# A change to a kernel

A Trainium2 kernel in Tile. Each change is traced through the code before it is run; then its result is given, and at the end why.

## The inputs

From the reference program:

~~~python
D_MODEL = 1024
BATCH = 1
SEQ = 128
DEPTH = 1
DEC_BATCH = 1
DEC_SEQ = 512
PAST_LEN = 128
GRID_W = 64
HEAD_DIM = 64
H_A = 8
H_B = 8
KV_B = 2
G_B = H_B // KV_B
W_A = H_A * HEAD_DIM
W_B = H_B * HEAD_DIM
KV_W_B = KV_B * HEAD_DIM
MIX_WIDTH = W_A + W_B
IN_WIDTH = 3 * W_A + W_B + 2 * KV_W_B
NA_ROWS = 8
NA_COLS = 16
SWA_WINDOW = 128
BLOCK = 128
D_FF = 2816
ROPE_THETA = 10000.0
EPS = 1e-6
NEG_INF = -1e30
kernel_name = 'hybrid_natten_swa_diffusion_step'
_first_inputs = setup_inputs
_narrow_inputs = setup_inputs
~~~

The reference program's inputs, by name, type and shape:

~~~text
x_prompt: float32 [1, 128, 1024]
x_sample: float32 [1, 512, 1024]
cache_a_k: float32 [1, 1, 128, 8, 64]
cache_a_v: float32 [1, 1, 128, 8, 64]
cache_b_k: float32 [1, 1, 128, 2, 64]
cache_b_v: float32 [1, 1, 128, 2, 64]
c: float32 [1, 1024]
c_ctx: float32 [1024]
w_mod: float32 [1, 1024, 6144]
b_mod: float32 [1, 6144]
g_mix_pre: float32 [1, 1024]
g_mix_post: float32 [1, 1024]
g_ffn_pre: float32 [1, 1024]
g_ffn_post: float32 [1, 1024]
w_in: float32 [1, 1024, 2304]
rpb_a: float32 [1, 8, 15, 31]
sink_b: float32 [1, 2, 4]
g_grp_a: float32 [1, 512]
g_grp_b: float32 [1, 512]
w_out: float32 [1, 1024, 1024]
w_up: float32 [1, 1024, 5632]
conv_w: float32 [1, 3, 5632]
conv_b: float32 [1, 5632]
w_down: float32 [1, 2816, 1024]
~~~

## The kernel

This version passes the check below. Parts that the changes do not touch are left out, as marked.

~~~python
from contextlib import ExitStack
import concourse.bass as bass
import concourse.tile as tile
from concourse import mybir
from concourse._compat import with_exitstack
from concourse.masks import make_identity
F32 = mybir.dt.float32
F32R = mybir.dt.float32r
ACTF = mybir.ActivationFunctionType
ALU = mybir.AluOpType
AX = mybir.AxisListType
D = 1024
KD = 8
# ... lines 14 to 16 left out
NF = 22
# ... lines 18 to 29 left out
):
# ... lines 31 to 50 left out
    ws_ = ctx.enter_context(tc.tile_pool(name="ws", bufs=1))
    wr_ = ctx.enter_context(tc.tile_pool(name="wr", bufs=2))
    pp_ = ctx.enter_context(tc.tile_pool(name="p", bufs=8))
    fp_ = ctx.enter_context(tc.tile_pool(name="fp", bufs=2))
    qp_ = ctx.enter_context(tc.tile_pool(name="q", bufs=2))
    pt_ = ctx.enter_context(tc.tile_pool(name="pt", bufs=6))
    sm_ = ctx.enter_context(tc.tile_pool(name="sm", bufs=24))
    dr_ = ctx.enter_context(tc.tile_pool(name="dr", bufs=1, space=bass.MemoryType.DRAM))
    psx = ctx.enter_context(ExitStack())
    psg = psx.enter_context(tc.tile_pool(name="psg", bufs=2, space=bass.MemoryType.PSUM))
    pss = psx.enter_context(tc.tile_pool(name="pss", bufs=2, space=bass.MemoryType.PSUM))
    pst = psx.enter_context(tc.tile_pool(name="pst", bufs=2, space=bass.MemoryType.PSUM))
    pso = psx.enter_context(tc.tile_pool(name="pso", bufs=2, space=bass.MemoryType.PSUM))
    def const(shape, name, dt=F32):
        return cp_.tile(shape, dt, tag=name, name=name)
# ... lines 66 to 75 stand in the diff
        return fp_.tile(shape, dt, tag="fp", name=name)
    def QT(shape, name, dt=F32):
        return qp_.tile(shape, dt, tag="q", name=name)
    def PT(shape, name, dt=F32):
        return pt_.tile(shape, dt, tag="pt", name=name)
    def SM(shape, name):
        return sm_.tile(shape, F32, tag="sm", name=name)
    PSB = {"g": psg, "s": pss, "t": pst, "o": pso}
    def PS(kind, name):
        return PSB[kind].tile([128, 512], F32, tag=kind, name=name)
    def f(ap):
        return ap.bitcast(F32)
    def act(out, in_, func=ACTF.Copy, **kw):
        return nc.scalar.activation(out=out, in_=in_, func=func, **kw)
    def tt(out, a, b, op, eng=None):
        return (eng or nc.vector).tensor_tensor(out=out, in0=a, in1=b, op=op)
    def ts(out, a, s1, s2, op0, op1=None, eng=None):
        e = eng or nc.vector
        if op1 is None:
# ... lines 95 to 98 left out
    def split(hi, lo, src):
        act(hi, src)
        tt(lo, src, f(hi), ALU.subtract)
    def mm(out, l, r, start, stop, **kw):
        return nc.tensor.matmul(out, l, r, start=start, stop=stop, skip_group_check=True, **kw)
    def mm3(out, lh, ll, rh, rl, start, stop):
        mm(out, lh, rh, start, False)
        mm(out, lh, rl, False, False)
        mm(out, ll, rh, False, stop)
# ... lines 108 to 111 left out
    cpad = const([128, KD, 32], "cpad")
    G1 = const([128, KD, 2], "G1")
    S1 = const([128, KD, 2], "S1")
    G2 = const([128, KD, 2], "G2")
    S2 = const([128, KD, 2], "S2")
# ... lines 117 to 126 left out
    def rstd(ss, n, name):
        v = SM([128, 1], name + "v")
        ts(v, ss, 1.0 / n, EPS, ALU.mult, ALU.add, eng=nc.gpsimd)
        r = SM([128, 1], name + "r")
        tt(r, v, nhalf, ALU.pow, eng=nc.gpsimd)
# ... lines 132 to 142 left out
    rp = FP([8, 15, 31], "rp")
    rows1 = FP([128, 128], "rows1")
    xp_ = [PT([128, 2, D], f"xs{t}") for t in range(3)]
# ... lines 146 to 162 left out
    def load_rows(n):
        for _ in range(n):
            src, dst = rows.pop(0)
# ... lines 166 to 173 left out
    rpx_ = PT([8, 2, 15, PW], "rpx")
# ... lines 175 to 179 left out
    scr = dr_.tile([2, 16, 120, PW], F32, name="scr")
    ftab = dr_.tile([2, 16, 120 * 32], F32, name="ftab")
# ... lines 182 to 187 left out
    def load_wm(k):
        t = wm[k] = U([128, 2, KD, 128], f"wm{k}")
        for i in range(2):
            o = i * D + k * 128
            nc.sync.dma_start(out=t[:, i], in_=wmod[:, o:o + 128].rearrange("(k p) f -> p k f", p=128))
    def load_vw(st):
        w = WS([128, 2, 512], "vw")
# ... lines 195 to 205 left out
    def load_ftab():
        for v in range(2):
            sv = scr[v, 0]
            nc.sync.dma_start(
                out=ftab[v].rearrange("q (a k) -> q a k", k=32),
                in_=bass.AP(tensor=sv.tensor, offset=sv.offset + 15, ap=[[120 * PW - 1, 16], [PW, 120], [1, 32]]),
            )
    traw = {}
    def load_traw(h):
        traw[h] = t = PB([128, 2, 256], f"traw{h}")
# ... lines 216 to 239 left out
    hH = [U([128, 4, T], "hH0", F32R), None]
    hL = [U([128, 4, T], "hL0", F32R), None]
    xnT = [U([128, 4, T], f"xnT{i}") for i in range(2)]
    def x_norm(t):
        junk = wr_.tile([128, D], F32R, tag="wh", name="junk")
        ss = SM([128, 1], "ssx")
        act(junk, xt[t], ACTF.Square, accum_out=ss)
        r = rstd(ss, D, "rx")
        ts(xt[t], xt[t], r, None, ALU.mult)
    def x_trans(t, kbs=(0, 1)):
        for kb in kbs:
            ps = PS("st"[kb], "pxs")
            for i in range(4):
                k = kb * 4 + i
                nc.tensor.transpose(ps[:, i * 128:i * 128 + 128], xt[t][:, k * 128:k * 128 + 128], ident)
            dst = xnT[kb][:, :, t * 128:t * 128 + 128]
            src = ps.rearrange("p (k t) -> p k t", k=4)
            if kb:
# ... lines 258 to 261 left out
    for t in range(1, 5):
# ... lines 263 to 265 left out
        if t == 2:
            ps = PS("o", "psr1")
            nc.tensor.transpose(ps[:, 0:16], rows1[0:16, :], ident[0:16, 0:16])
            nc.vector.tensor_copy(T1[:, 0:16], ps[:, 0:16])
            for t_, o in ((0, W_CC), (1, W_C)):
                act(cpad[:, :, t_], T1[:, o:o + 8], ACTF.Silu)
        x_trans(t - 1)
    def rows_mod():
        ps = PS("o", "psr1")
        nc.tensor.transpose(ps[:, 0:72], rows1[0:72, :], ident[0:72, 0:72])
        nc.vector.tensor_copy(T1[:, 16:72], ps[:, 16:72])
    def rows_late():
        ps = PS("o", "psr1")
        nc.tensor.transpose(ps[:, 0:32], rows1[96:128, :], ident[96:128, 96:128])
        nc.vector.tensor_copy(T1[:, 72:104], ps[:, 0:32])
        for o, n in ((W_GF, 8), (W_GMP, 16)):
            ts(T1[:, o:o + n], T1[:, o:o + n], D ** 0.5, None, ALU.mult, eng=nc.gpsimd)
        ts(nsink, sink, -1.0, None, ALU.mult, eng=nc.gpsimd)
    class Stream:
        def __init__(self, srcs):
            self.srcs, self.w, self.s, self.nl, self.ns, self.nt = srcs, {}, {}, 0, 0, 0
        def load(self):
            if self.nl < len(self.srcs):
                w = self.w[self.nl] = WS([128, KD, 128], "wst", 1 if self.nl == 0 else 0)
                for o, n, f0 in self.srcs[self.nl]:
                    nc.sync.dma_start(
                        out=w[:, :, o:o + n], in_=win[:, f0:f0 + n].rearrange("(k p) f -> p k f", p=128))
                self.nl += 1
        def split(self):
            if self.ns < len(self.srcs):
                wh = wr_.tile([128, KD, 128], F32R, tag="wh", name="wh")
                wl = wr_.tile([128, KD, 128], F32R, tag="wl", name="wl")
                w = self.w.pop(self.ns)
                act(wh, w)
                if self.ns:
                    tt(wl, w, f(wh), ALU.subtract, eng=nc.vector if self.ns < 3 else nc.gpsimd)
                else:
                    for s_, e in ((slice(0, 4), nc.vector), (slice(4, 8), nc.gpsimd)):
                        tt(wl[:, s_], w[:, s_], f(wh[:, s_]), ALU.subtract, eng=e)
                self.s[self.ns] = (wh, wl)
                self.ns += 1
                if self.ns > 1:
                    self.load()
        def take(self):
            self.nt += 1
            return self.s.pop(self.nt - 1)
# ... lines 312 to 315 left out
    def ada_mm(ps_, chunks, c0, n):
        for k in range(KD):
            g = k % 4
            nc.tensor.matmul(
                ps_[32 * g:32 * g + 32, c0:c0 + n], cpad[:, k, :], chunks(k),
                start=(k < 4), stop=(k >= 4), tile_position=(0, 32 * g), skip_group_check=True,
            )
    hx = PT([128, 2, KD, 128], "hx", F32R)
    hxH, hxL = hx[:, 0], hx[:, 1]
    def hh(k, lo, s):
        return (hL if lo else hH)[k // 4][:, k % 4, s]
    pv_ = [None] * 5
    vwt = {}
    VS = [slice(512, 640), None, slice(64, 192), slice(192, 320), slice(320, 448)]
    VO = (0, 2, 3, 4, 1)
    mps = {}
    def ada_a(k, i):
        if i == 0:
            mps[k] = PS("o", "psada")
        ada_mm(mps[k], lambda j: wm[k][:, i, j, :], 128 * i, 128)
        if i == 1:
            m = PB([128, 512], "m_sb")
            act(m[:, 0:256], mps[k][:, 0:256])
            mps[k] = m
    def ada_c(k):
        ps_ = PS("s", "pscol")
        m = mps[k]
        for i in range(2):
            nc.tensor.matmul(ps_[:, 2 * i:2 * i + 2], m[:, i * 128:i * 128 + 128], sel[:, 0:2], start=True, stop=True)
        bb = lambda i: T1[:, W_MODT + 8 * i + k:W_MODT + 8 * i + k + 1].to_broadcast([128, 2])
        tt(S1[:, k, :], ps_[:, 0:2], bb(0), ALU.add)
        tmp = SM([128, 2], "gtmp")
        tt(tmp, ps_[:, 2:4], bb(1), ALU.add)
        ts(G1[:, k, :], tmp, 1.0, T1[:, W_GM + k:W_GM + k + 1], ALU.add, ALU.mult)
    def vw_split(st):
        wh = wr_.tile([128, 2, 512], F32R, tag="wh", name="vwh")
        wl = wr_.tile([128, 2, 512], F32R, tag="wl", name="vwl")
        for j in (slice(0, 1), slice(1, 2)) if st == 0 else (slice(0, 2),):
            act(wh[:, j], vw[st][:, j])
            tt(wl[:, j], vw[st][:, j], f(wh[:, j]), ALU.subtract, eng=nc.gpsimd)
        vwt[st] = (wh, wl)
    def hidden(k):
        kb, kk = k // 4, k % 4
        if k == 4:
            hH[1] = U([128, 4, T], "hH1", F32R)
            hL[1] = U([128, 4, T], "hL1", F32R)
        hf = QT([128, T], "hf")
        for c_, t_ in ((slice(512, 640), 0), (slice(0, 512), 1)):
            g_, s_ = G1[:, k, t_:t_ + 1], S1[:, k, t_:t_ + 1]
            act(hH[kb][:, kk, c_], xnT[kb][:, kk, c_], ACTF.Identity, scale=g_, bias=s_)
            ts(hf[:, c_], xnT[kb][:, kk, c_], g_, s_, ALU.mult, ALU.add)
        tt(hL[kb][:, kk, :], hf, f(hH[kb][:, kk, :]), ALU.subtract)
        for hx, hs in ((hxH, hH[kb]), (hxL, hL[kb])):
            nc.gpsimd.tensor_copy(hx[:, k, 0:64], f(hs[:, kk, 448:512]))
            nc.gpsimd.tensor_copy(hx[:, k, 64:128], f(hs[:, kk, 0:64]))
    def va_mm(t, k):
        wh, wl = vwt[k // 2]
        l_ = (hxH[:, k, :], hxL[:, k, :]) if t == 1 else (hh(k, 0, VS[t]), hh(k, 1, VS[t]))
        mm3(pv_[t], l_[0], l_[1], wh[:, k % 2, :], wl[:, k % 2, :], k == 0, k == KD - 1)
    CC = {}
    def load_cc(p):
        cc = CC[p] = FP([128, 3, 128], "cc")
# ... lines 378 to 391 left out
    for t, kd in zip(VO, "ggost"):
        pv_[t] = PS(kd, "psv")
    for k in range(KD - 1):
        for j, t in enumerate(VO):
            va_mm(t, k)
            if j == 1:
                ada_c(k + 1)
                hidden(k + 1)
                if k == 6:
                    stream.split()
# ... lines 402 to 423 left out
    def tab_ops(h, perm_engs):
        if h % 2 == 0:
            tp = PT([128, 2, 896], f"tab{h}")
# ... lines 427 to 429 left out
        def perm(n, o, v, j0, nj, p0, p1):
            def run():
                b_ = traw[h][p0:p1, v, :]
                src = bass.AP(tensor=b_.tensor, offset=b_.offset + 7 * 32 + j0 * 8,
                              ap=[list(b_.ap[0]), [8, nj], [-32, 8], [1, 8]])
                dst = tb[p0:p1, o:o + nj * 64].rearrange("p (j r c) -> p j r c", r=8, c=8)
                e = perm_engs[n % len(perm_engs)]
                act(dst, src) if e is nc.scalar else e.tensor_copy(dst, src)
# ... lines 438 to 447 left out
    def wtile(src, f0):
        w = WS([128, KD, 128], "wst")
        nc.sync.dma_start(out=w, in_=src[:, f0:f0 + 128].rearrange("(k p) f -> p k f", p=128))
        wh = wr_.tile([128, KD, 128], F32R, tag="wh", name="wh")
        wl = wr_.tile([128, KD, 128], F32R, tag="wl", name="wl")
        split(wh, wl, w)
        return wh, wl
    def splits(*parts):
        for h_, l_, s_ in parts:
            act(h_, s_)
        for h_, l_, s_ in parts:
            tt(l_, s_, f(h_), ALU.subtract)
# ... lines 460 to 464 left out
    def tgemm(w, ch):
        wh, wl = w
        ps_ = PS("g", "psg")
        s_ = slice(ch * 320, ch * 320 + 320)
        sd = side_gen(ps_[:, 320:450], m128)
        yield next(sd, 0.0)
        for k in range(KD):
            mm3(ps_[:, 0:320], wh[:, k, :], wl[:, k, :], hh(k, 0, s_), hh(k, 1, s_), k == 0, k == KD - 1)
            if k == 1:
                flush()
            if ch and k == 3 and stream.nt > 1:
                stream.split()
            yield 0.41 + (next(sd, 0.0) if k in (2, 7) else 0.0)
        pend.append(lambda: next(sd, 0.0))
        return ps_
    RW = [slice(0, 64), slice(64, 128)]
# ... lines 481 to 485 left out
    def k_ctx(kt, src, step, cnt):
# ... lines 487 to 489 left out
        split(dst(0), dst(1), src.unsqueeze(1).to_broadcast([128, cnt, 128]))
    def prompt_k_out(kp, dst):
        pt = PS("t", "pst")
        nc.tensor.transpose(pt[:, 0:128], kp, ident)
        ko = FP([128, 128], "ko")
# ... lines 495 to 497 left out
    def qk_gen(p):
        q = QT([128, 2, T], f"q{p}", F32R)
        if p:
            load_cc(p)
        cc = CC.pop(p)
        w = stream.take()
        ps0 = yield from tgemm(w, 0)
        pend.append(lambda: split(q[:, 0, 0:320], q[:, 1, 0:320], ps0[:, 0:320]))
        ps1 = yield from tgemm(w, 1)
        pend.append(lambda: split(q[:, 0, 320:640], q[:, 1, 320:640], ps1[:, 0:320]))
# ... lines 508 to 515 left out
        pt = PS("t", "pst")
# ... lines 517 to 527 left out
    def soft1(ps_, W, tab, hd=None):
# ... lines 529 to 559 left out
    def o_put(o, N, dH, dL, view, t0, n, ss, then=None):
# ... lines 561 to 574 left out
        ps_ = PS("o", "psst")
# ... lines 576 to 641 left out
    def prompt_job(qkt, ko, V, dst, n, ss, sk, then=None):
        t_ = []
        def job():
            q, kt = qkt()
            hv = [PS("s", "psS") for _ in range(2)]
            scores(hv, q, slice(512, 640), kt, ko, 128)
# ... lines 648 to 653 left out
            if sk is not None:
                tt(nm, nm, nsink[:, sk:sk + 5:4], ALU.min)
            pb = PB([128, 512], "P")
# ... lines 657 to 660 left out
            if sk is not None:
                es = SM([128, 2], "es2")
                tt(es, nm, sink[:, sk:sk + 5:4], ALU.add)
                act(es, es, ACTF.Exp)
            yield
            if sk is not None:
                tt(sm, sm, es, ALU.add)
# ... lines 668 to 672 left out
            pst_ = PS("t", "psT")
# ... lines 674 to 676 left out
            t = PB([128, 2, 256], "pt", F32R)
            t_.append(t)
            act(t[:, 0, :], pst_[:, 0:256])
            yield
            tt(t[:, 1, :], pst_[:, 0:256], f(t[:, 0, :]), ALU.subtract)
            yield
        def fin():
            t = t_[0]
            ob = PS("o", "psO")
            for e in range(2):
                cs_ = slice(e * 128, e * 128 + 128)
                pv_mm(ob, [(cs_, V(e), t[:, 0, cs_], t[:, 1, cs_])])
            yield 0.0
            o = PB([128, 512], "o32")
# ... lines 691 to 695 left out
    def stat(ss, dst):
        v = SM([128, 5], "stv")
        ts(v, ss, 1.0 / 512, EPS, ALU.mult, ALU.add, eng=nc.gpsimd)
        tt(dst, v, nhalf.to_broadcast([128, 5]), ALU.pow, eng=nc.gpsimd)
    m128 = T2[:, 0:128]
    sides = []
    def side_load(i=1):
        if sides and sides[0][1] is None:
            cb = sides[0][0]
            w = sides[0][1] = WS([128, KD, 128], "wms", i)
            nc.sync.dma_start(
                out=w, in_=wmod[:, cb * 128:cb * 128 + 128].rearrange("(k p) f -> p k f", p=128))
    def side_gen(ps_, m_, ahead=True):
        if not sides:
            return
        cb, w = sides.pop(0)
        what, k = cb // 8, cb % 8
        ada_mm(ps_, lambda k_: w[:, k_, :], 0, 128)
        yield 0.5
        act(m_, ps_[:, 0:128])
# ... lines 716 to 718 left out
        nc.tensor.matmul(ps_[:, 128:130], m_, sel[:, 0:2], start=True, stop=True, skip_group_check=True)
        yield 0.11
        bb = T1[:, W_MODT + cb:W_MODT + cb + 1].to_broadcast([128, 2])
        if what == 3:
            tt(S2[:, k, :], ps_[:, 128:130], bb, ALU.add)
        else:
            tmp = SM([128, 2], "gtmp")
            tt(tmp, ps_[:, 128:130], bb, ALU.add)
            if what == 4:
                ts(G2[:, k, :], tmp, 1.0, T1[:, W_GF + k:W_GF + k + 1], ALU.add, ALU.mult)
            else:
                gc = (W_GMP if what == 2 else W_GFP) + k
                ts((G1 if what == 2 else S1)[:, k, :], tmp, T1[:, gc:gc + 1], None, ALU.mult)
# ... lines 732 to 734 left out
    def fill_run(us, last=None):
        carry[0] += us
        while fill and carry[0] > 0:
            try:
                d = next(fill[0][1])
                if d is None:
                    break
                carry[0] -= d
            except StopIteration:
                name = fill.pop(0)[0]
                if last is not None and name == last:
# ... lines 746 to 748 left out
    class Pipe:
        p2 = p1 = cur = (None, None)
        fins = []
        def step(self):
            for x in list(self.fins):
                d = next(x[0], None)
                if d is None:
# ... lines 756 to 758 left out
        def slot(self, pre, nxt, fin, us):
            j2, f2 = self.p2
            j1 = self.p1[0]
# ... lines 762 to 782 left out
            for fn in bg[:4]:
                bg.pop(0)()
            fill_run(us / 2)
            self.p2, self.p1, self.cur = self.p1, self.cur, (nxt, fin)
# ... lines 787 to 790 left out
    def put_vb(t, src):
        d = (vb1 if t < 3 else vb2)[:, t % 3, :, :].rearrange("p h (s d) -> p h s d", s=2)
        split(d[:, :, 0, :], d[:, :, 1, :], src.rearrange("p (h d) -> p h d", h=2))
    def rope(src, o, n, dH, dL):
        mask = [i ^ 16 for i in range(32)]
        rx = FP([128, 2, 320], "rx")
# ... lines 797 to 800 left out
        tt(x_, x_, sh, ALU.add)
        js = slice(o // 64, (o + n) // 64)
        split(jview(dH)[:, js], jview(dL)[:, js], x_.rearrange("p (j r c) -> p j r c", r=8, c=8))
    def kb_gen():
        nonlocal kvU, kbt, vb1, vb2, cs
        cs_t = PT([128, 1664], "cs")
# ... lines 807 to 809 left out
        kvU = U([128, 2576], "kvU", F32R)
        kbt = kvU[:, 0:1792].rearrange("p (e c) -> p e c", e=2)
        vb1 = kvU[:, 1792:2560].rearrange("p (t h d) -> p t h d", t=3, h=2)
        kx = FP([128, 640], "kx")
# ... lines 814 to 821 left out
        p1 = yield from tgemm(w, 1)
        vb2 = U([128, 3, 2, 128], "vb2", F32R)
        pt = PS("t", "pstb")
        nc.tensor.transpose(pt[:, 0:128], ccb[:, 0], ident)
        def last():
            rope(p1[:, 0:192], 320, 192, dH, dL)
            split(kbt[:, 0, 768:896], kbt[:, 1, 768:896], p1[:, 192:320])
            nc.vector.tensor_copy(kbp, p1[:, 192:320])
# ... lines 830 to 833 left out
    def vb_gen():
        w = stream.take()
        vbT = FP([128, T], "vbT")
        vv = jview(vbT[:, 0:512])
        p0 = yield from tgemm(w, 0)
        pend.append(lambda: act(vv[:, 0:5], p0[:, 0:320].rearrange("p (j r c) -> p j r c", j=5, r=8)))
        p1 = yield from tgemm(w, 1)
        def a():
            act(vv[:, 5:8], p1[:, 0:192].rearrange("p (j r c) -> p j r c", j=3, r=8))
            act(vbT[:, 512:640], p1[:, 192:320])
            pend.append(b)
        def b():
            pt = PS("t", "pstb")
# ... lines 847 to 849 left out
        def c_(pt):
            for t in range(4):
                put_vb(1 + t, pt[:, t * 128:t * 128 + 128])
            pt2 = PS("t", "pstb")
            nc.tensor.transpose(pt2[:, 0:128], vbT[:, 512:640], ident)
            pend.append(lambda: d_(pt2))
        def d_(pt2):
            put_vb(0, pt2[:, 0:128])
            vbo = FP([128, 128], "vbo")
# ... lines 859 to 862 left out
    def qb_gen(g):
        q = QB[g] = QT([128, 2, T], f"qb{g}", F32R)
# ... lines 865 to 868 left out
        p1 = yield from tgemm(w, 1)
        def last():
            rope(p1[:, 0:192], 320, 192, dH, dL)
            split(q[:, 0, 512:640], q[:, 1, 512:640], p1[:, 192:320])
# ... lines 873 to 876 left out
    def window_jobs(g):
        pts = [None, None]
        def tile_job(t):
            q = QB[g]
            ks, W = KB[t]
            ps2 = [PS("s", "psS") for _ in range(2)]
            scores(ps2, q, slice(128 * t, 128 * t + 128), kbt, ks, W)
# ... lines 884 to 889 left out
            pst2 = [PS("t", "psT") for _ in range(2)]
            for kv in range(2):
                for n, c0 in enumerate(TW[t]):
                    if c0 is not None:
# ... lines 894 to 896 left out
            if t == 0:
                for kv in range(2):
                    al = U if g == 3 and kv else PT
# ... lines 900 to 906 left out
            for kv in range(2):
                for a, b in rs:
                    lH, lL = (x[:, 4 * t + a:4 * t + b, :] for x in pts[kv])
                    tt(lL, pc[kv][:, a:b, :], f(lH), ALU.subtract)
            yield
        def fin():
            o = PB([128, 512], "o32")
            for kv in range(2):
                ob = PS("o", "psO")
                B = lambda a, b, n: tuple(x[:, a:b:n, :] for x in pts[kv])
                pv_mm(ob, [
                    (slice(0, 512), vbt(5, kv), *B(0, 16, 4)),
                    (slice(0, 256), vbt(1, kv), *B(2, 6, 3)),
                    (slice(0, 384), vbt(2, kv), *B(3, 10, 3)),
                    (slice(128, 512), vbt(3, kv), *B(7, 14, 3)),
                    (slice(256, 512), vbt(4, kv), *B(11, 15, 3)),
# ... lines 923 to 929 left out
    def load_wo(grp, half, i, pool=None, ws=None):
        if pool is None:
            t = U([128, 2, 2, 512], "wo", F32R)
            H, L = t[:, 0], t[:, 1]
        else:
            H, L = (pool.tile([128, 2, 512], F32R, tag=g_, name="wo" + g_) for g_ in ("wh", "wl"))
        fs = slice(half * 512, half * 512 + 512)
        raw = []
        def load():
            w = WS([128, 2, 512], "wo", ws)
            raw.append(w)
# ... lines 941 to 949 left out
        def put(j, lo):
            kk = 2 * i + j
            gcol = T1[:, (W_GB if grp else W_GA) + kk:(W_GB if grp else W_GA) + kk + 1]
            if lo:
                stt(L[:, j], raw[0][:, j], gcol, f(H[:, j]), ALU.mult, ALU.subtract)
            else:
                act(H[:, j], raw[0][:, j], scale=gcol)
        return (H, L), [load] + [lambda j=j, lo=lo: put(j, lo) for j in range(2) for lo in range(2)]
# ... lines 958 to 960 left out
    Y = {}
    drained = []
    wa = {}
    def wa_gen(half):
        yield 0.0
        for t in range(5):
            if half == 0 and t % 2 == 0:
                while t == 4 and not drained:
                    yield None
                y2 = PT([128, 2, D], f"Y{t}")
                Y[t], Y[t + 1] = y2[:, 0], y2[:, 1]
            ps_ = PS("g", "psya")
            sl = slice(t * 128, t * 128 + 128)
            for k in range(4):
                mm3(ps_, oa[0][:, k, sl], oa[1][:, k, sl], *(x[:, k % 2] for x in wa[half, k // 2]), k == 0, k == 3)
# ... lines 976 to 978 left out
            pend.append(lambda t=t, ps_=ps_: act(Y[t][:, half * 512:half * 512 + 512], ps_, scale=rA[:, t:t + 1]))
    Vt = [U([128, 5, 4, 2, 64], f"V{i}", F32R) for i in range(2)]
    def v_put(t):
# ... lines 982 to 984 left out
        if t == 0:
            vo = FP([128, 512], "vo")
# ... lines 987 to 992 left out
    stream.split()
# ... lines 994 to 1008 left out
    oa = [U([128, 4, T], f"oa{i}", F32R) for i in range(2)]
    ob_ = []
    def pre_natten(p):
        def run():
# ... lines 1013 to 1019 left out
            else:
                fill.append(("kb", kb_gen()))
# ... lines 1022 to 1024 left out
    def pre_window(g):
        def run():
            fill_run(1e9)
            for _ in range(4 if g == 0 else 1):
                flush()
            if g == 0:
                ob_.extend(U([128, 4, T], f"ob{i}", F32R) for i in range(2))
            if g == 2:
                wa[0, 0], ops = load_wo(0, 0, 0, wr_, 0)
                bg.extend(ops)
            if g == 3:
                wa[0, 1], ops = load_wo(0, 0, 1, wr_, 0)
# ... lines 1037 to 1045 left out
    slots = []
# ... lines 1047 to 1062 left out
                pre = lambda: stat(ssA, rA)
            slots.append((pre, job, fin, us))
            pre = None
        slots.append((None, *prompt_job(
            lambda g=g: (QB[g], kbt), 768, lambda kv: vbt(0, kv),
            lambda g=g: [o[:, g, 0:128] for o in ob_], g, ssB, g), us))
    for sl in slots:
        pipe.slot(*sl)
    for n in range(9):
        if n == 3:
            drained.append(1)
        pipe.slot(None, None, None, 2.0)
    fill.append(("wa1", wa_gen(1)))
# ... lines 1076 to 1086 stand in the diff
                        cols[:, half * 4 + i, t_:t_ + 1].to_broadcast([128, 128]), ident)
                o_ = gt[:, t_, half * 512:half * 512 + 512]
                if half:
                    act(o_, ps_)
                else:
                    nc.vector.tensor_copy(o_, ps_)
        return gt[:, 0], gt[:, 1]
    gg1 = load_gate(G1, "gga")
    wb = {}
    for half in range(2):
        for i in range(2):
            wb[half, i], ops = load_wo(1, half, i)
            run_ops(ops)
    h2H = [U([128, 4, 644], f"h2H{i}", F32R) for i in range(2)]
    h2L = [U([128, 4, 644], f"h2L{i}", F32R) for i in range(2)]
    PADS = (128, 641, 642, 643)
    for h_ in h2H + h2L:
        for o in PADS:
            nc.vector.memset(f(h_[:, :, o:o + 1]), 0.0)
    TO = [0, 129, 257, 385, 513]
# ... lines 1107 to 1112 stand in the diff
        srcs = (conv_w[0, 0], conv_w[0, 1]) if i == 0 else (conv_w[0, 2], conv_b[0])
        for j in range(2):
            nc.sync.dma_start(out=rows[j * 44:j * 44 + 44, :], in_=srcs[j].rearrange("(a b) -> a b", b=128))
        ps = PS("s", "psr2")
        nc.tensor.transpose(ps[:, 0:88], rows[0:88, :], ident[0:88, 0:88])
        nc.vector.tensor_copy(T2[:, i * 88:i * 88 + 88], ps[:, 0:88])
    xrp = [PT([128, 2, D], "xr") for _ in range(2)] + [None]
    xr = {}
    def load_x(t):
        if xrp[t // 2] is None:
            xrp[t // 2] = PT([128, 2, D], "xr")
        xr[t] = xrp[t // 2][:, t % 2, :]
        nc.sync.dma_start(out=xr[t], in_=(xp if t == 0 else xs[(t - 1) * 128:t * 128, :]))
    def rsq(a, b, name):
        v = SM([128, 1], name + "v")
        ts(v, a, b, D * EPS, ALU.add, ALU.add, eng=nc.gpsimd)
        r = SM([128, 1], name + "r")
        tt(r, v, nhalf, ALU.pow, eng=nc.gpsimd)
        return r
    ss2, xns = {}, {}
    HV = [slice(0, 512), slice(512, 1024)]
    pj = {}
    def p_mm(t, half):
        sl = slice(t * 128, t * 128 + 128)
        ps_ = pj[t, half] = PS("gso"[(2 * t + half) % 3], "psyb")
        for k in range(4):
            mm3(ps_, ob_[0][:, k, sl], ob_[1][:, k, sl], *(x[:, k % 2] for x in wb[half, k // 2]), k == 0, k == 3)
    def p_y(t, half):
        if half == 0:
            ss2[t] = SM([128, 2], "ssy")
        yh = Y[t][:, HV[half]]
        stt(yh, pj.pop((t, half)), rB[:, t:t + 1], yh, ALU.mult, ALU.add)
    def p_sq(t, half):
        jk = PB([128, 512], "jk")
        act(jk, Y[t][:, HV[half]], ACTF.Square, accum_out=ss2[t][:, half:half + 1])
    def p_z(t, half):
        yh = Y[t][:, HV[half]]
        tt(yh, yh, gg1[0 if t == 0 else 1][:, HV[half]], ALU.mult, eng=(nc.vector if half else nc.gpsimd))
    def p_r(t):
        ry[t] = rsq(ss2[t][:, 0:1], ss2[t][:, 1:2], "ry")
    def p_x(t):
        stt(Y[t], Y[t], ry[t], xr[t], ALU.mult, ALU.add)
    def p_sx(t):
# ... lines 1156 to 1161 stand in the diff
    ry = {}
    FG = []
    def p_T(t):
        for kb in range(2):
            pt = PS("t", "psh2")
            if t > 2:
                hf = FG[kb][:, :, TO[t]:TO[t] + 128]
            else:
                hf = PB([128, 512], "h2f").rearrange("p (k t) -> p k t", k=4)
            hfs[t, kb] = pt, hf
            for kk in range(4):
                k = kb * 4 + kk
                nc.tensor.transpose(pt[:, kk * 128:kk * 128 + 128], xns[t][:, k * 128:k * 128 + 128], ident)
    def p_h(t, kb, kks, dve=False):
        pt, hf = hfs[t, kb]
        ty = 0 if t == 0 else 1
        for kk in kks:
            k = kb * 4 + kk
            ks = slice(kk * 128, kk * 128 + 128)
            if dve:
                ts(hf[:, kk], pt[:, ks], G2[:, k, ty:ty + 1], S2[:, k, ty:ty + 1], ALU.mult, ALU.add)
            else:
                act(hf[:, kk], pt[:, ks], ACTF.Identity, scale=G2[:, k, ty:ty + 1], bias=S2[:, k, ty:ty + 1])
    def p_s(t, kb, lo):
        hv = hfs[t, kb][1]
        h_, l_ = (x[kb][:, :, TO[t]:TO[t] + 128] for x in (h2H, h2L))
        if lo:
            tt(l_, hv, f(h_), ALU.subtract)
        else:
            act(h_, hv)
    def p_e(t):
        h0, h1 = (hfs[t, kb][1] for kb in range(2))
# ... lines 1194 to 1206 stand in the diff
        p_h(t, 1, (0, 1))
        p_s(t, 1, 0)
    wu, wraw = {}, {}
    def up_w(fi, gv, early=False, part=0):
        f0 = (gv * NF + fi) * 128
        if early and part == 0:
            wraw[fi, gv] = WS([128, KD, 128], "wst")
            nc.sync.dma_start(out=wraw[fi, gv], in_=wup[:, f0:f0 + 128].rearrange("(k p) f -> p k f", p=128))
        elif early:
            if part == 1:
                u = PT([128, 2, KD, 128], "wu", F32R)
                wu[fi, gv] = u[:, 0], u[:, 1]
            h_, l_ = wu[fi, gv]
            if part == 1:
                act(h_, wraw[fi, gv])
            else:
                tt(l_, wraw[fi, gv], f(h_), ALU.subtract)
        else:
            wu[fi, gv] = wtile(wup, f0)
    up = {}
    raw = {}
    def up_mm(fi, gv, ch, bank=None):
        wh, wl = wu[fi, gv]
        cs_ = (C1, C2)[ch]
        if bank is None:
            bank = PS("g" if (fi, gv, ch) == (1, 1, 0) else "gsot"[(2 * fi + gv) % 4], "psu")[:, 0:HC]
        up[fi, gv, ch] = bank
        for k in range(KD):
            mm3(bank, wh[:, k, :], wl[:, k, :], h2H[k // 4][:, k % 4, cs_], h2L[k // 4][:, k % 4, cs_],
                k == 0, k == KD - 1)
    def up_ev(fi, gv, ch):
        if (fi, gv) not in raw:
            if fi == 0:
                raw[fi, gv] = FP([128, 644], "raw")
            else:
                if gv == 0:
                    raw["q"] = QT([128, 2, 644], "raw1")
                raw[fi, gv] = raw["q"][:, gv]
        act(raw[fi, gv][:, (C1, C2)[ch]], up.pop((fi, gv, ch)))
    cvs = {}
    def conv_a(fi, gv, src):
        fo = gv * NF + fi
        if fi not in cvs:
            cvs[fi] = QT([128, 2, 642], "cv")
        act(cvs[fi][:, gv], src[:, 0:642], ACTF.Identity, scale=T2[:, 44 + fo:45 + fo], bias=T2[:, 132 + fo:133 + fo])
    def conv_d(fi, gv, src):
        fo = gv * NF + fi
        o_ = cvs[fi][:, gv]
        stt(o_[:, 1:642], src[:, 0:641], T2[:, fo:fo + 1], o_[:, 1:642], ALU.mult, ALU.add)
        stt(o_[:, 0:641], src[:, 1:642], T2[:, 88 + fo:89 + fo], o_[:, 0:641], ALU.mult, ALU.add)
    def silu(fi):
        act(cvs[fi][:, 0], cvs[fi][:, 0], ACTF.Silu)
    def gate_mul(fi):
        cv = cvs.pop(fi)
        tt(cv[:, 0], cv[:, 0], cv[:, 1], ALU.mult)
        nc.sync.dma_start(out=aD[fi], in_=cv[:, 0])
    for t in range(4):
        load_x(t)
    for gv in range(2):
# ... lines 1266 to 1270 left out
    def side_next():
        for x in sides:
            if x[1] is None:
                x[1] = WS([128, KD, 128], "wms")
# ... lines 1275 to 1278 left out
    def tick():
        tn[0] += 1
        for g_ in list(act_sides):
            if next(g_, None) is None:
                act_sides.remove(g_)
        if sides and len(act_sides) < 2 and tn[0] > 7:
            g_ = side_gen(PS("gso"[len(sides) % 3], "psada"), PB([128, 128], "m2"), False)
            act_sides.append(g_)
            next(g_)
# ... lines 1288 to 1290 left out
    def p_hs(t):
        p_h(t, 0, range(4))
        p_h(t, 1, (2, 3), True)
        p_s(t, 0, 0)
        p_s(t, 0, 1)
    p_mm(0, 0)
    p_y(0, 0)
    p_sq(0, 0)
    p_z(0, 0)
    for t in range(5):
        p_mm(t, 1)
        if t == 4:
# ... lines 1303 to 1310 stand in the diff
            if t > 2:
                tick()
        p_y(t, 1)
# ... lines 1314 to 1319 stand in the diff
            p_hl1(t - 2)
        p_x(t)
        if t == 4:
            break
        tick()
        if t > 2:
            tick()
        if 1 < t < 4:
            p_s(t - 2, 1, 1)
            p_e(t - 2)
        p_mm(t + 1, 0)
        p_y(t + 1, 0)
# ... lines 1332 to 1347 left out
            load_x(4)
    up_w(1, 0, True, 1)
    up_w(1, 0, True, 2)
    p_sx(4)
    tick()
    up_mm(0, 1, 0)
    tick()
    p_T(3)
    p_n(4)
    up_w(1, 1, True, 1)
    p_hs(3)
    tick()
# ... lines 1360 to 1369 stand in the diff
    p_hl1(4)
    p_s(4, 1, 1)
    up_ev(0, 1, 0)
    up_mm(1, 1, 0)
    p_e(4)
    up_ev(1, 0, 0)
    up_ev(1, 1, 0)
    psx.close()
# ... lines 1378 to 1432 stand in the diff
    J = [(0, 191), (191, HC)]
# ... lines 1434 to 1443 stand in the diff
    B11, B21, B22 = (h2H[0], h2L[0], C1), (h2H[1], h2L[1], C1), (h2H[1], h2L[1], C2)
    T1_, T2_, T3_, T4_ = (*TF, C2), (*TF, C1), (*TG, C2), (*TG, C1)
# ... lines 1446 to 1556 stand in the diff
            act(jk, pd[t], ACTF.Square, accum_out=ssd[half][t])
            if half == 0:
                if t % 4 == 0:
                    y0t.append(PT([128, 4, 512], f"y0{t // 4}"))
                tt(y0t[t // 4][:, t % 4], pd[t], g_, ALU.mult)
                return
            r = rsq(ssd[0][t], ssd[1][t], "rd")
            yb = PB([128, 512], "yb")
            tt(yb, pd[t], g_, ALU.mult)
            dst = yp if t == 0 else ys[(t - 1) * 128:t * 128, :]
            for h_, y_ in enumerate((y0t[t // 4][:, t % 4], yb)):
                stt(Y[t][:, HV[h_]], y_, r, Y[t][:, HV[h_]], ALU.mult, ALU.add)
                nc.sync.dma_start(out=dst[:, HV[h_]], in_=Y[t][:, HV[h_]])
        wk = []
        for kk in range(11):
            w = WS([128, 2, 512], "wd")
            nc.sync.dma_start(
                out=w, in_=wdn[kk * 256:kk * 256 + 256, fs].rearrange("(k p) f -> p k f", p=128))
            wh = wr_.tile([128, 2, 512], F32R, tag="wh", name="wdh")
# ... lines 1576 to 1590 stand in the diff
                for j in range(2):
                    down(t, wk[kk], 2 * kk + j, j)
            fin(t)
def _consts():
    import numpy as np
    pos = np.zeros((2, 512), np.float32)
    n = 0
    for j in range(8):
        for r in range(8):
            for cc in range(8):
                pos[0, n] = r
                pos[1, n] = j * 8 + cc
# ... lines 1603 to 1628 left out
def kernel(**inputs):
# ... lines 1630 to 1637 left out
    for name in _INS + _CONST:
        a = _np.ascontiguousarray(consts[name] if name in consts else inputs[name])
        arrays[f"in_{name}_dram"] = a
        args.append(nc.dram_tensor(f"in_{name}_dram", a.shape, _mybir.dt.from_np(a.dtype), kind="ExternalInput").ap())
    for i, (shape, dtype) in enumerate(_OUTS):
        dt = _mybir.dt.from_np(_np.dtype(dtype))
        args.append(nc.dram_tensor(f"out_{i}_dram", shape, dt, kind="ExternalOutput").ap())
# ... lines 1645 to 1648 left out
~~~

## The check

Each version is built for the chip and then run in the instruction-level simulator with its race detector on. The run must end, and the outputs must be finite and agree with the reference within bounds. A version can fail by a data race, a semaphore race, a deadlock, NaN or inf, wrong values, a read of memory that it has not written, or a refusal by the build. The simulator fills memory that was never written with NaN and refuses most reads of bytes that still belong to an earlier tile. Tile gives a tile its slot at its first write; tiles of one tag take their slots in the order in which the code first writes them, while other ready work may be reordered; a deadlock over slots is found when the kernel is built. The race detector takes semaphore waits and drains, with what follows from them, as order. Queue order serves between TensorE's matmuls and transposes, except in the row-tile case below; on another engine it does not order a compute instruction's write after an earlier compute instruction's read, whatever the distance. It also counts as data races, when nothing orders them, two engines on one PSUM bank and 32-partition quadrant, reads included; two matmuls from different row tiles of one tiling mode into one bank and quadrant; and two Pool instructions in which different Q7 cores both read or both write the same 16 partitions, the cores being counted from each operand's start partition. A wait on an engine's compute instruction covers its earlier compute instructions. Most reads of SBUF or PSUM bytes last written under another tensor's name are refused, padding included.

## Change 1, to the kernel above

~~~diff
--- before.py
+++ after.py
@@ -66,10 +66,10 @@
     def U(shape, name, dt=F32):
         return up_.tile(shape, dt, tag="u", name=name)
     wsn = [0]
-    def WS(shape, name, i=None):
+    def WS(shape, name, i=None, dt=F32):
         if i is None:
             i = wsn[0] = 1 - wsn[0]
-        return ws_.tile(shape, F32, tag=f"ws{i}", name=name)
+        return ws_.tile(shape, dt, tag=f"ws{i}", name=name)
     def PB(shape, name, dt=F32):
         return pp_.tile(shape, dt, tag="p", name=name)
     def FP(shape, name, dt=F32):
@@ -1076,11 +1076,11 @@
     fill_run(1e9)
     flush()
     stat(ssB, rB)
-    def load_gate(cols, name):
+    def load_gate(cols, name, bank=None):
         gt = PT([128, 2, D], name)
         for t_ in range(2):
             for half in range(2):
-                ps_ = PS("s", "psgt") if name == "gga" else pmm.tile([128, 512], F32, tag="m", name="psgt")
+                ps_ = PS("s", "psgt") if bank is None else bank[:, half * 512:half * 512 + 512]
                 for i in range(4):
                     nc.tensor.transpose(
                         ps_[:, i * 128:i * 128 + 128],
@@ -1107,6 +1107,7 @@
     HC = 322
     C1, C2 = slice(0, HC), slice(HC, 2 * HC)
     hD = dr_.tile([2, 128, 4, 644], F32, name="hD")
+    yD = dr_.tile([5, 128, D], F32, name="yD")
     aD = dr_.tile([NF, 128, 642], F32, name="aD")
     for i in range(2):
         rows = PB([128, 128], "rows2")
@@ -1156,6 +1157,7 @@
         xns[t] = QT([128, D], "xn")
         act(xns[t], Y[t], ACTF.Square, accum_out=ss2[t][:, 0:1])
         ry[t] = rsq(ss2[t][:, 0:1], zero, "rx1")
+        nc.gpsimd.dma_start(out=yD[t], in_=Y[t])
     def p_n(t):
         ts(xns[t], Y[t], ry[t], None, ALU.mult)
     hfs = {}
@@ -1194,13 +1196,13 @@
         tt(h1, h1, h0, ALU.subtract, eng=nc.gpsimd)
         if t < 3:
             for kb, h_ in enumerate((h0, h1)):
-                nc.sync.dma_start(out=hD[kb, :, :, TO[t]:TO[t] + 128], in_=h_)
+                nc.gpsimd.dma_start(out=hD[kb, :, :, TO[t]:TO[t] + 128], in_=h_)
     def fg_load():
         for kb in range(2):
             t_ = U([128, 4, 644], f"fg{kb}")
             FG.append(t_)
-            for o in PADS:
-                nc.gpsimd.memset(t_[:, :, o:o + 1], 0.0)
+            for o, n in ((128, 1), (641, 3)):
+                nc.gpsimd.memset(t_[:, :, o:o + n], 0.0)
             for a, b in ((0, 128), (129, 385)):
                 nc.sync.dma_start(out=t_[:, :, a:b], in_=hD[kb, :, :, a:b])
     def p_hl1(t):
@@ -1303,8 +1305,6 @@
             for gv in range(2):
                 up_w(1, gv, True)
             p_s(2, 1, 1)
-            p_e(2)
-            fg_load()
             up_mm(0, 0, 0)
         if t < 4:
             tick()
@@ -1314,6 +1314,9 @@
         p_sq(t, 1)
         p_z(t, 1)
         p_r(t)
+        if t == 4:
+            p_e(2)
+            fg_load()
         if t > 0:
             p_n(t - 1)
         if 1 < t < 4:
@@ -1360,10 +1363,10 @@
     p_hl1(3)
     up_w(1, 1, True, 2)
     p_s(3, 1, 1)
-    p_e(3)
     up_mm(1, 0, 0)
     while act_sides:
         tick()
+    p_e(3)
     up_ev(0, 0, 0)
     p_T(4)
     p_hs(4)
@@ -1378,55 +1381,57 @@
     def pool2(name, bufs):
         return psx.enter_context(
             tc.tile_pool(name=name, bufs=bufs, space=bass.MemoryType.PSUM, reuse_waits="tile"))
-    pzx, pyy, pmm = pool2("pzx", 2), pool2("pyy", 2), pool2("pmm", 2)
-    ZS, XS = slice(512 - HC, 512), slice(512, 512 + HC)
+    pzx, pyy = pool2("pzx", 2), pool2("pyy", 2)
+    LS, RS = slice(512 - HC, 512), slice(512, 512 + HC)
+    LR = slice(512 - HC, 512 + HC)
     def zx():
         return pzx.tile([128, 1024], F32, tag="zx", name="zx")
-    R, SA, SB, OA, OSA, OSB, OC, ZX, YY, VV = ({} for _ in range(10))
+    def yy():
+        return pyy.tile([128, 1024], F32, tag="y", name="yy")
+    R, S_, OA, OSA, OSB, OC, ZX, YY, SV = ({} for _ in range(9))
     def r_load(u):
+        if u >= NF:
+            return
         R[u] = PT([128, 2, KD, 128], "wraw")
         for gv in range(2):
             f0 = (gv * NF + u) * 128
             nc.sync.dma_start(out=R[u][:, gv], in_=wup[:, f0:f0 + 128].rearrange("(k p) f -> p k f", p=128))
     def sums(u):
+        if u >= NF:
+            return
         r = R[u]
         a11, a12, a21, a22 = r[:, 0, 0:4], r[:, 0, 4:8], r[:, 1, 0:4], r[:, 1, 4:8]
-        b = SB[u] = WS([128, KD, 128], "sb", 0)
-        a = SA[u] = WS([128, KD, 128], "sa", 1)
+        s_ = S_[u] = PT([128, 2, KD, 128], "wsum")
         g = nc.gpsimd
-        tt(b[:, 0:4], a21, a22, ALU.add, eng=g)
-        tt(a[:, 0:4], a11, a21, ALU.subtract, eng=g)
-        tt(a[:, 4:8], b[:, 0:4], a11, ALU.subtract, eng=g)
-        tt(b[:, 4:8], a12, a[:, 4:8], ALU.subtract, eng=g)
-    def wr2(n):
-        return [wr_.tile([128, n, 128], F32R, tag=g_, name="o" + g_) for g_ in ("wh", "wl")]
+        tt(s_[:, 0, 0:4], a21, a22, ALU.add, eng=g)
+        tt(s_[:, 1, 0:4], a11, a21, ALU.subtract, eng=g)
+        tt(s_[:, 1, 4:8], s_[:, 0, 0:4], a11, ALU.subtract, eng=g)
+        tt(s_[:, 0, 4:8], a12, s_[:, 1, 4:8], ALU.subtract, eng=g)
     def u2():
         t_ = U([128, 2, KD, 128], "ou", F32R)
         return t_[:, 0], t_[:, 1]
-    def hi(o, src):
-        act(o[0], src)
     def lo(o, src):
         tt(o[1], src, f(o[0]), ALU.subtract)
     def a_hi(u):
         OA[u] = u2()
-        hi(OA[u], R[u][:, 0])
+        act(OA[u][0], R[u][:, 0])
     def a_lo(u):
         lo(OA[u], R[u][:, 0])
     def c_hi(u):
-        OC[u] = wr2(4)
-        hi(OC[u], R[u][:, 1, 4:8])
+        OC[u] = [PB([128, 4, 128], "oc", F32R) for _ in range(2)]
+        act(OC[u][0], R[u][:, 1, 4:8])
     def c_lo(u):
         lo(OC[u], R[u][:, 1, 4:8])
     def sa_hi(u):
-        OSA[u] = wr2(KD)
-        hi(OSA[u], SA[u])
+        OSA[u] = [wr_.tile([128, KD, 128], F32R, tag=g_, name="o" + g_) for g_ in ("wh", "wl")]
+        act(OSA[u][0], S_[u][:, 1])
     def sa_lo(u):
-        lo(OSA[u], SA[u])
+        lo(OSA[u], S_[u][:, 1])
     def sb_hi(u):
-        OSB[u] = u2()
-        hi(OSB[u], SB[u])
+        OSB[u] = u2() if u % 2 else [WS([128, KD, 128], "osb", i, F32R) for i in range(2)]
+        act(OSB[u][0], S_[u][:, 0])
     def sb_lo(u):
-        lo(OSB[u], SB[u])
+        lo(OSB[u], S_[u][:, 0])
     F_, G_ = FG
     TF = [U([128, 4, 644], f"tf{i}", F32R) for i in range(2)]
     TG = [U([128, 4, 644], f"tg{i}", F32R) for i in range(2)]
@@ -1434,10 +1439,9 @@
     def t_sums(j):
         a, b = J[j]
         p1, p2 = slice(a, b), slice(HC + a, HC + b)
-        g = nc.gpsimd
-        tt(F_[:, :, p2], F_[:, :, p2], F_[:, :, p1], ALU.subtract, eng=g)
-        tt(F_[:, :, p1], F_[:, :, p1], G_[:, :, p2], ALU.add, eng=g)
-        tt(G_[:, :, p1], G_[:, :, p1], G_[:, :, p2], ALU.subtract, eng=g)
+        tt(F_[:, :, p2], F_[:, :, p2], F_[:, :, p1], ALU.subtract)
+        tt(F_[:, :, p1], F_[:, :, p1], G_[:, :, p2], ALU.add)
+        tt(G_[:, :, p1], G_[:, :, p1], G_[:, :, p2], ALU.subtract)
     def t_hl(t_, src, cs_):
         act(t_[0][:, :, cs_], src[:, :, cs_])
         tt(t_[1][:, :, cs_], src[:, :, cs_], f(t_[0][:, :, cs_]), ALU.subtract)
@@ -1446,111 +1450,114 @@
     def prod(out, o, k0, b, start=False):
         for k in range(4):
             mm3(out, o[0][:, k0 + k], o[1][:, k0 + k], b[0][:, k, b[2]], b[1][:, k, b[2]], start and k == 0, k == 3)
-    def tail_x(u):
-        src = ZX.pop(u)[:, 512 - HC:512 + HC]
-        conv_a(u, 0, src)
-        conv_d(u, 0, src)
-    def tail_v(u):
-        src = VV.pop(u)
-        conv_a(u, 1, src)
-        conv_d(u, 1, src)
+    def src(u, gv):
+        return raw[u, gv] if u < 2 else (ZX, YY)[gv][u][:, LR]
     def unit(u):
         n, p = u + 1, u - 1
         more, first = n < NF, u == 2
-        ZX[u] = zx()
-        YY[u] = pyy.tile([128, 512], F32, tag="y", name="yy")
-        VV[u] = FP([128, 644], "vv")
-        z, x, y = ZX[u][:, ZS], ZX[u][:, XS], YY[u][:, 0:HC]
+        ZX[u], YY[u] = zx(), yy()
+        z, x, y = ZX[u][:, LS], ZX[u][:, RS], YY[u][:, LS]
         prod(x, OA[u], 0, B11, True)
+        if first:
+            conv_d(0, 1, src(0, 1))
+            conv_d(0, 0, src(0, 0))
+        else:
+            tt(YY[p][:, RS], ZX[p][:, RS], SV.pop(p)[:, C2], ALU.add)
         if not first:
-            tail_v(p)
+            conv_a(p, 1, src(p, 1))
         act(z, x)
+        sb_hi(u)
+        if not first:
+            conv_d(p, 1, src(p, 1))
+        prod(y, OSA[u], 0, T3_, True)
+        c_hi(u)
+        SV[u] = FP([128, 644], "sv")
+        act(SV[u][:, C2], y)
+        if first:
+            silu(0)
+            gate_mul(0)
+        sb_lo(u)
+        sums(u + 2)
+        c_lo(u)
+        r_load(u + 3)
+        if not first:
+            prod(ZX[p][:, RS], OSB.pop(p), 4, B22)
         if more:
             a_hi(n)
             a_lo(n)
-        if not first:
-            prod(ZX[p][:, XS], OSB.pop(p), 4, B22)
-            tail_x(p)
-        sb_hi(u)
-        prod(y, OSA[u], 0, T3_, True)
-        act(VV[u][:, C2], y)
+        if first:
+            conv_a(p, 1, src(p, 1))
+            conv_d(p, 1, src(p, 1))
+        conv_a(p, 0, src(p, 0))
+        conv_d(p, 0, src(p, 0))
         prod(x, OSA.pop(u), 4, T2_)
-        sb_lo(u)
-        if not first:
-            silu(p)
-            gate_mul(p)
-        act(VV[u][:, C1], x)
-        prod(y, OC.pop(u), 0, T4_)
+        act(SV[u][:, C1], x)
+        prod(z, OA.pop(u), 4, B21)
         if more:
-            sums(n)
-        prod(z, OA.pop(u), 4, B21)
-        tt(VV[u][:, C1], YY.pop(u)[:, 0:HC], VV[u][:, C1], ALU.add)
-        if more:
-            c_hi(n)
-            c_lo(n)
             sa_hi(n)
             sa_lo(n)
-        if u + 2 < NF:
-            r_load(u + 2)
+        silu(p)
+        gate_mul(p)
+        prod(y, OC.pop(u), 0, T4_)
+        tt(y, y, SV[u][:, C1], ALU.add)
         prod(x, OSB[u], 0, T1_)
-        tt(VV[u][:, C2], x, VV[u][:, C2], ALU.add)
-    zz = [zx() for _ in range(2)]
-    for gv in range(2):
-        up_mm(0, gv, 1, zz[gv][:, ZS])
     r_load(2)
     t_sums(0)
     t_hl(TG, G_, slice(HC, HC + 191))
+    for gv in range(2):
+        up_mm(0, gv, 1, zx()[:, LS])
     t_sums(1)
+    sums(2)
+    t_hl(TG, G_, slice(HC + 191, 2 * HC))
     for gv in range(2):
         up_ev(0, gv, 1)
-    t_hl(TG, G_, slice(HC + 191, 2 * HC))
-    zz = [zx() for _ in range(2)]
-    for gv in range(2):
-        up_mm(1, gv, 1, zz[gv][:, ZS])
-    sums(2)
+    r_load(3)
     t_hl(TF, F_, C1)
-    t_hl(TG, G_, C1)
-    t_hl(TF, F_, C2)
+    gg2 = load_gate(S1, "ggb", yy())
+    up_mm(1, 0, 1, yy()[:, LS])
+    up_mm(1, 1, 1, zx()[:, LS])
     a_hi(2)
     a_lo(2)
+    t_hl(TG, G_, C1)
     sa_hi(2)
     sa_lo(2)
-    c_hi(2)
-    c_lo(2)
+    t_hl(TF, F_, C2)
+    sums(3)
+    r_load(4)
     for gv in range(2):
         up_ev(1, gv, 1)
-    r_load(3)
-    for u in range(2):
-        for gv in range(2):
-            conv_a(u, gv, raw[u, gv])
-            conv_d(u, gv, raw[u, gv])
-        silu(u)
-        gate_mul(u)
+    for gv in (1, 0):
+        conv_a(0, gv, src(0, gv))
     for u in range(2, NF):
         unit(u)
-        if u == 8:
-            gg2 = load_gate(S1, "ggb")
     p = NF - 1
-    prod(ZX[p][:, XS], OSB.pop(p), 4, B22)
-    tail_v(p)
-    tail_x(p)
+    tt(YY[p][:, RS], ZX[p][:, RS], SV.pop(p)[:, C2], ALU.add)
+    prod(ZX[p][:, RS], OSB.pop(p), 4, B22)
+    for gv in (1, 0):
+        conv_a(p, gv, src(p, gv))
+        conv_d(p, gv, src(p, gv))
     silu(p)
     gate_mul(p)
     psx.close()
     pdd = pool2("pdd", 8)
     manual.close()
     y0t = []
+    ah = {}
     ssdc = const([128, 10], "ssdc")
     ssd = [[ssdc[:, half * 5 + t:half * 5 + t + 1] for t in range(5)] for half in range(2)]
     for half in range(2):
         fs = slice(half * 512, half * 512 + 512)
         pd = [pdd.tile([128, 512], F32, tag="d", name=f"psd{half}{t}") for t in range(5)]
-        ah = {}
+        if half:
+            for t in range(0, 5, 2):
+                y2 = PT([128, 2, D], f"x1{t}")
+                for i in range(min(2, 5 - t)):
+                    Y[t + i] = y2[:, i]
+                    nc.sync.dma_start(out=Y[t + i], in_=yD[t + i])
         def down(t, wk, f0, j):
-            aH, aL = ah[f0 // 4]
-            i = f0 % 4
+            aH, aL = (ah[f0 // 2][:, h_] for h_ in range(2))
             sl = slice(TO[t], TO[t] + 128)
-            mm3(pd[t], aH[:, i, sl], aL[:, i, sl], wk[0][:, j, :], wk[1][:, j, :], f0 == 0, f0 == NF - 1)
+            mm3(pd[t], aH[:, j, sl], aL[:, j, sl], wk[0][:, j, :], wk[1][:, j, :], f0 == 0, f0 == NF - 1)
         def fin(t):
             g_ = gg2[0 if t == 0 else 1][:, fs]
             jk = PB([128, 512], "jk2")
@@ -1576,15 +1583,17 @@
             wl = wr_.tile([128, 2, 512], F32R, tag="wl", name="wdl")
             split(wh, wl, w)
             wk.append((wh, wl))
-            u, i2 = kk // 2, 2 * (kk % 2)
-            if i2 == 0:
-                ah[u] = (U([128, 4, 642], "aH", F32R), U([128, 4, 642], "aL", F32R))
-            ar = (QT if half else PT)([128, 2, 642], "ar")
-            nc.sync.dma_start(out=ar, in_=aD[2 * kk:2 * kk + 2].rearrange("j p t -> p j t"))
-            split(ah[u][0][:, i2:i2 + 2, :], ah[u][1][:, i2:i2 + 2, :], ar)
+            if half == 0:
+                ar = PT([128, 2, 642], "ar")
+                nc.sync.dma_start(out=ar, in_=aD[2 * kk:2 * kk + 2].rearrange("j p t -> p j t"))
+                ah[kk] = U([128, 2, 2, 642], "a", F32R)
+                split(ah[kk][:, 0], ah[kk][:, 1], ar)
             if kk < 10 - half:
+                if kk == 1 and half == 0:
+                    for j in range(2):
+                        down(4, wk[0], j, j)
                 for j in range(2):
-                    for t in range(5):
+                    for t in range(5 if kk or half else 4):
                         down(t, wk[kk], 2 * kk + j, j)
         for t in range(5):
             for kk in range(10 - half, 11):
~~~

### Trace

1. The hunks, in order.
- `WS` gains `dt`; tags ws0/ws1 unchanged.
- `load_gate` takes a `bank`.
- New DRAM tile `yD`; `p_sx` stores `Y[t]` there from the gpsimd queue.
- `p_e` stores to `hD` from gpsimd. The `fg_load` pads become two memsets.
- `p_e(2)`/`fg_load()` move after `p_r(4)`. `p_e(3)` moves after the tick loop.
- `pmm` goes and `pyy` becomes two-bank tiles. `S_` (PT), `OC` (PB) and `OSB` (WS or U) are rehomed, and `SV` (FP) replaces `VV`. `t_sums` goes to VectorE.
- `unit` is reordered with results left in PSUM, and a new prologue and epilogue are written.
- The down stage keeps 11 `ah` tiles over both halves, reloads Y from `yD`, and delays t=4 at kk=0.

2. Pads and FG. `((128, 1), (641, 3))` covers columns 128 and 641 to 643, the same set as `PADS`. Data columns are 0:128 and 129:385 from `hD`. Tiles 3 and 4 fill 385:513 and 513:641 through `hf = FG[kb][...]`. `p_T(3)` is issued after the loop, so FG exists by then. All 644 columns are written before `t_sums`.

3. `p_e` moves. `p_e(2)` overwrites h1 in place, after `p_s(2, 1, 1)` has read it. `p_e(3)` follows `p_s(3, 1, 1)`, and `t_sums` comes later. The two `h2f` PB tiles of t=2 live longer, across one or two `jk` and at most two `m2`, which fits 8 slots. `up_mm(0, 0, 0)` reads h2H/h2L, not FG, so it does not wait on the moved load.

4. `yD`. `dma_start(out=yD[t], in_=Y[t])` follows `p_x(t)`, and Y is only read after that (`p_n`). Does the reload race with the store? `yD` is a pool tile, so Tile tracks write then read and waits on the completion semaphore. Queue order is not relied on. In half 1, y2 tiles are loaded for t=0..4; the unused half of the last y2 is never read.

5. PSUM space. pzx 2×2 banks plus pyy 2×2 banks make 8. LS = 190:512 lies in the first bank and RS = 512:834 in the second, so each matmul stays in one bank.

6. Slots of zx. #1 and #2 take `up_mm(0, gv, 1)`, #3 takes `up_mm(1, 1, 1)`, ZX[2] is #4. ZX[u] needs ZX[u-2], last read by `conv_d(p, 0, ...)` in unit u-1, earlier in code. YY[u] needs YY[u-2], last read by `conv_d(p, 1, ...)` in the same earlier unit. The gate tile and `up_mm(1, 0, 1)` take the two yy slots first, and both are evacuated before units 2 and 3 need them.

7. Seeded accumulation. `act(z, x)` seeds z from ScalarE, then `prod(z, OA.pop(u), 4, B21)` runs with no start. The Trainium skill's PSUM page says such a matmul adds only where the written bit is set, and engine writes do not set it. Who sets it for LS in both slots? #1 and #2 each write LS by matmul with start, and they are issued back to back on TensorE before either evacuation, so they hold different slots. Afterwards no start enters the LS banks of pzx except `up_mm(1, 1, 1)`, which sets the same columns again. y begins with start every time. The seed is added.

8. Algebra. x = P1; z = P1 + A12·B21 = C11. y = P7, saved to SV C2. x += S2·T2, saved to SV C1. y += A22·T4, then `tt(y, y, SV[u][:, C1], ALU.add)` gives C21. x += P5; the next unit's `tt(YY[p][:, RS], ZX[p][:, RS], SV.pop(p)[:, C2], ...)` gives C22 before `prod(ZX[p][:, RS], OSB.pop(p), 4, B22)` turns x into C12. LR of ZX is C11|C12 and of YY is C21|C22. These are the removed version's sums. Each DVE add has one PSUM input and writes fp32, as that page allows.

9. Bank conflicts. ScalarE `conv_a` and DVE `conv_d` read the same banks, but they are ordered through `cvs`, and Tile serialises same-bank pairs within a tensor. The add that reads ZX[p] precedes the accumulation into it by tracked WAR.

10. FP (2 slots). `raw[0, 0]` and `raw[0, 1]` fill both. SV[2] is first written after both `conv_d(0, ...)` calls, so it gets a slot. SV[p] is popped before SV[u] is written.

11. QT (2 slots). raw1 and cvs[0] fill both. cvs[1] is first written after `gate_mul(0)`, cvs[2] in unit 3 after raw1's last read, `conv_d(1, 0)`. No cycle.

12. PT (6 slots). The prologue takes R2, S2, R3, gg2, S3, R4. Earlier holders are the Y tiles (ending at `p_n(4)` and the `yD` stores), the last xr and the two wu; the wu are released by `up_mm(1, ...)`, before S3 and R4 in code. In unit u, S[u+2] takes S[u]'s slot after `sb_lo(u)`, and R[u+3] takes R[u]'s after `c_lo(u)`. Middle trip u=10: gg2, R11, R12, R13, S11, S12 make six. At the end `u >= NF` returns. Half 1 needs gg2, two y0t and three x1: six exactly, with `ar` released.

13. OSB. Even u uses ws0/ws1: OSB[2] is popped in unit 3 and OSB[4] written in unit 4. Odd u uses U. Both parts are written as F32R before `mm3`. OSA[n] is written after `OSA.pop(u)`. OC takes two PB tiles per unit.

14. U. In units: h2 4, TF/TG 4, OA two, OSB one; a shortage only delays `a_hi(n)` until `prod(z, OA.pop(u), ...)`, which does not need it. In the down stage, is there room for `ah[0..10]`, all held until half 1? That needs 11 slots. A tile is 2·2·642 = 2568 words, within the 2576 of kvU. The bufs of `up_` are in left-out lines. The old unit's two OA and one OSB beside eight fixed tiles would fill 11. The count stays open.

15. Down stage. At kk=0, t=0..3 start; at kk=1, `down(4, wk[0], j, j)` issues f0=0 with start, then f0=1, before t=4's kk=1 terms. `aH[:, j, sl]` ends at 641, inside 642. wk[0] is still held, with two buffers per tag. In half 1 all `ah` exist.

16. `t_sums` on VectorE: both SBUF inputs start at partition 0, so the different-quadrant hang does not arise, and in-place operands coincide exactly. `load_gate(S1, ...)` comes after `while act_sides`, which drains the sides that write S1. Its second pass over the bank is ordered by the tile's own dependencies.

17. Weighing. No fault is shown by the printed lines. The riskiest access is the eleven retained `ah` tiles: a U pool with fewer than eleven buffers would deadlock at build. Next is the seeded z, closed by the two `up_mm(0, gv, 1, zx()[:, LS])` calls. The forecast is a pass, with a slot deadlock as the main alternative.

Verdict before the run: it passes the check (chance of passing: 70 in 100).

### Result

The version passed the check. It also gave the right result on a Trainium2 chip.

## Why change 1 passed

A near version deadlocked:

~~~text
DeadlockException: Deadlock detected!
Tile wsum_5336 (needed by I-5337, InstTensorTensor from kernel.py::91) is waiting for a slot of tag 'pt' of pool 'pt' (bufs=6); all of that tag's slots are held by ggb_5198, wraw_5122, wraw_5192, wraw_5285, wsum_5183, wsum_5280.
Tile cv_5312 (needed by I-5313, InstActivation from kernel.py::89) is waiting for a slot of tag 'q' of pool 'q' (bufs=2); all of that tag's slots are held by cv_5290, raw1_5105.
If the tiles on a line above must be live at the same time, raise bufs= for their tag or give some of them another tag.
  line 1651, in kernel: with _tile.TileContext(nc) as tc:
~~~

From that version to this one:

~~~diff
--- before.py
+++ after.py
@@ -1462,8 +1462,8 @@
             conv_d(0, 1, src(0, 1))
             conv_d(0, 0, src(0, 0))
-            silu(0)
         else:
             tt(YY[p][:, RS], ZX[p][:, RS], SV.pop(p)[:, C2], ALU.add)
-        conv_a(p, 1, src(p, 1))
+        if not first:
+            conv_a(p, 1, src(p, 1))
         act(z, x)
         sb_hi(u)
@@ -1474,4 +1474,7 @@
         SV[u] = FP([128, 644], "sv")
         act(SV[u][:, C2], y)
+        if first:
+            silu(0)
+            gate_mul(0)
         sb_lo(u)
         sums(u + 2)
@@ -1484,6 +1487,6 @@
             a_lo(n)
         if first:
+            conv_a(p, 1, src(p, 1))
             conv_d(p, 1, src(p, 1))
-            gate_mul(0)
         conv_a(p, 0, src(p, 0))
         conv_d(p, 0, src(p, 0))
~~~

The pass turns on tag `q`, which has two slots. On entry to `unit(2)` `raw1` and `cvs[0]` hold both. `cvs[1]` gets its slot at `conv_a(1, 1, ...)`, and the first slot to come free is that of `cvs[0]`, after the multiply and store in `gate_mul(0)`.

This version writes `silu(0)` and `gate_mul(0)` under `if first:`, before `sb_lo(u)`, and only later `conv_a(p, 1, src(p, 1))`. Nothing `gate_mul(0)` needs lies behind the new tile.

The near version called `conv_a(p, 1, ...)` before `act(z, x)` and `gate_mul(0)` after `conv_d(p, 1, ...)`. Its message has `cv_5312` waiting on `cv_5290` and `raw1_5105`, likely `cvs[1]` against `cvs[0]` and raw1. `conv_d(1, 1)` needs that tile, and `gate_mul(0)` stands after it on VectorE. `sb_hi(2)` stands after the blocked activation on ScalarE, so likely `sb_lo(2)` never frees `wsum_5183`, and `wsum_5336` (S[4]) finds all six `pt` slots held.

The deciding rule, from code and message: where each engine keeps its written order, the last use that frees a slot must not stand behind a use of the tile waiting for it. No reordering rescued the near order; the message does not print why.

The trace in hindsight. Step 11 decided it: "cvs[1] is first written after gate_mul(0)" is exactly the order the near version lacked. Step 12's six `pt` tiles, R2, S2, R3, gg2, S3, R4, match the six holders in the message. Step 17 ranked the eleven `ah` tiles as the main risk, resting on `up_` bufs in left-out lines. The pass settles that they build, though the count stays unprinted. It also supports the seeded z of step 7, on the chip too, since the chip result was right.

To carry over. When a unit's calls are reordered in code with two-slot tags where each engine keeps its written order, check for each new tile that the last use freeing its slot is written ahead of every instruction that needs the new tile, on each engine involved.
